# A change to a kernel

A Trainium2 kernel in raw Bass. Each change is traced through the code before it is run; then its result is given, and at the end why.

## The inputs

From the reference program:

~~~python
D_MODEL = 1024
BATCH = 1
SEQ = 256
DEPTH = 2
ATT_HEADS = 8
ATT_QK_DIM = 64
ATT_V_DIM = 2 * ATT_QK_DIM
ATT_QK_WIDTH = ATT_HEADS * 2 * ATT_QK_DIM
ATT_WIDTH = ATT_HEADS * ATT_V_DIM
ROPE_THETA = 10000.0
Q_BLOCK = 128
CONV_WIDTH = 1024
CONV_KERNEL = 31
DN_HEADS = 8
DN_HEAD_DIM = 128
DN_WIDTH = DN_HEADS * DN_HEAD_DIM
DN_SHORT_CONV = 4
DN_CHUNK = 64
N_BRANCHES = 3
RMS_EPS = 1e-6
LN_EPS = 1e-5
IN_WIDTHS = (ATT_QK_WIDTH, ATT_QK_WIDTH, ATT_WIDTH, ATT_WIDTH,
             2 * CONV_WIDTH, CONV_WIDTH,
             DN_WIDTH, DN_WIDTH, DN_WIDTH, DN_WIDTH, DN_HEADS, DN_HEADS,
             N_BRANCHES * D_MODEL)
IN_DIM = sum(IN_WIDTHS)
_first_inputs = first_inputs
_narrow_inputs = first_inputs
CTX_LEN = 256
GRID_W = 64
N_HEADS = 8
N_KV_HEADS = 2
KV_GROUP = N_HEADS // N_KV_HEADS
HEAD_DIM = 128
ATTN_WIDTH = N_HEADS * HEAD_DIM
KV_WIDTH = N_KV_HEADS * HEAD_DIM
ROPE_AXIS_DIM = HEAD_DIM // 2
HYENA_WIDTH = D_MODEL // 2
HYENA_PROJ = 3 * HYENA_WIDTH
def setup_inputs(seed=0):
    out = dict(first_inputs(seed))
    for name, value in second_inputs(seed + 1).items():
        if name != "x":
            out[name + "_2"] = value
    return out
def setup_inputs(seed=0):
    import zlib
    import numpy as np
    out = dict(_drawn_inputs(seed))
    spreads = {}
    factors = {'ctx_2': 5.777,
     'b_mod_2': 5.959,
     'norm_mix_2': 3.162,
     'q_norm_2': 8.0,
     'k_norm_2': 8.0,
     'conv_b_2': 8.0,
     'filt_b1_2': 3.381,
     'filt_b2_2': 4.342,
     'filt_freq_2': 6.013,
     'norm_ffn_2': 2.822}
    for name, (base, spread) in spreads.items():
        noise = np.random.default_rng([zlib.crc32(name.encode()), seed]).standard_normal(out[name].shape)
        drawn = base * np.exp(spread * noise) if base else spread * noise
        out[name] = jnp.asarray(drawn.astype(out[name].dtype))
    for name, factor in factors.items():
        out[name] = (out[name] * factor).astype(out[name].dtype)
    return out
~~~

## The kernel

This version passes the check below. Parts that the changes do not touch are left out, as marked.

~~~python
import math
import numpy as np
import concourse.bass as bass
from concourse import mybir
from contextlib import ExitStack
P = 128
D = 1024
KD = D // P
T = 256
NT = T // P
DEPTH = 2
HEADS = 8
QK_DIM = 64
CONV_K = 31
SHORT_K = 4
HY = 512
KH = HY // P
HY_TAPS = 3
D_FF = 2816
KF = D_FF // P
N_MOD = 6
# ... lines 22 to 29 stand in the diff
def constants():
    f = np.float64
# ... lines 32 to 52 left out
    rot2 = np.zeros((P, P))
# ... lines 54 to 58 left out
    half = P // 2
# ... lines 60 to 66 left out
    tt = np.linspace(0.0, 1.0, T)[:, None]
# ... lines 68 to 90 left out
    for name, v in (("lam_init", [0.8 - 0.6 * math.exp(-0.3 * l) for l in range(DEPTH)]),):
        c[name] = np.tile(np.array(v)[None], (P, 1))
# ... lines 93 to 100 stand in the diff
           "dn_conv_w": DEPTH * 24 * SHORT_K, "dn_a_log": DEPTH * HEADS, "dn_dt_bias": DEPTH * HEADS,
           "dn_norm_w": DEPTH, "final_norm_w": KD, "lam_qk": DEPTH * 4 * QK_DIM, "w_ba": DEPTH * KD * 16,
           "c": KD * 2, "b_mod": DEPTH * N_MOD * KD, "norm_mix": DEPTH * KD, "q_norm": DEPTH, "k_norm": DEPTH,
# ... lines 104 to 106 left out
def starts(widths):
    at, out = 0, {}
    for k, n in widths.items():
        out[k] = at
# ... lines 111 to 116 stand in the diff
LAG = 2
ATT_STEPS = 2 * HEADS
# ... lines 119 to 149 left out
def chunk_order():
    out = []
    for l in range(DEPTH):
# ... lines 153 to 159 stand in the diff
        add("cz", EARLY_CZ // 2, EARLY_CZ)
        out += sum(att_fill(l), []) + mods(l, "att") + whole(sum(delta_fill(l), []))
        add("dz", 0, 8)
# ... lines 163 to 165 left out
    for l in range(DEPTH):
        add = lambda name, a, b: out.extend((name, l, i) for i in range(a, b))
# ... lines 168 to 179 left out
ORDER = chunk_order()
MOD_TURNS = [("modt", l, i) for l in range(DEPTH) for i in range(MODS)]
CHUNK = {x: j for j, x in enumerate(ORDER)}
TAKEN = [x for x in ORDER if x[0] in ("ag", "cz", "c_out", "az", "a_out", "dz", "d_out", "w_out", "oa", "oh", "w_out2", "down")
         or (x[0] == "gu" and x[2] % 2)]
# ... lines 185 to 200 stand in the diff
    AX = mybir.AxisListType
# ... lines 202 to 224 stand in the diff
        at_l = sb("at_l", 2, 2)
        lam = sb("lam", 8)
        mod = sb("mod", DEPTH, N_MOD * KD, 2)
        mod_rows = sb("mod_rows", 2, 512)
        gains = sb("gains", 2, KD, 2)
# ... lines 230 to 240 left out
        pg = ctx.enter_context(nc.psum_tensor("pg", [P, 4, 512], F32))
        ps = ctx.enter_context(nc.psum_tensor("ps", [P, 4, 512], F32))
        ps_flat = ps[:, :, :].rearrange("p a b -> p (a b)")
# ... lines 244 to 249 stand in the diff
        ident, ones, eps6, eps5 = C("ident"), C("ones"), C("eps6"), C("eps5")
        tab = C("tab1").rearrange("p (a b) -> p a b", a=2)
        assert CONST_AT["ident"] >= 4 * HY
# ... lines 253 to 257 left out
        V = cut(big, 4096, NT, D)
        U = cut(big, 6144, KD, CONV_K - 1 + T)
        DN = cut(big, 8432, 24, T)
        raw = cut(big, 14576, 4, SHORT_K - 1 + T)
        CV = X[:, :, T:2 * T]
# ... lines 263 to 281 left out
        VX = cut(big, 10240, KH, 2 * T)
        hraw = cut(big, 12288, 4, T + 2)
        VTK = cut(big, 13320, 4, HY)
        AF = cut(big, 0, KF, 2 * T)
        MG2 = [cut(big, at, KH, 2 * T)[:, m, :] for at in (4096, 8192) for m in range(KH)]
        W4 = cut(at_buf, 0, 2 * HY)
        HQ = cut(at_buf, 1024, T)
        RR = cut(at_buf, 1280, 3, T)
# ... lines 290 to 301 stand in the diff
        HN_BASE2 = [8, 11]
        ROPE2 = [16, 21]
        IT2 = [[(h, s, b) for h in range(HEADS) for s in range(n) for b in range(NT)] for n in N_SEQ]
        IT2_BASE = [0, len(IT2[0])]
        DQ_N, DK_N, ATT_N, DO_N = range(4)
# ... lines 307 to 312 left out
        early = slice(CONST_AT[EARLY[0]], CONST_AT[EARLY[1]])
        block = ctx.enter_context(nc.Block())
        @block.sync
        def _(sp):
# ... lines 317 to 323 stand in the diff
                for s in range(RING):
                    sp.wait_ge(sem("slot_free"), (r - 1) * RING + (s + 1))
                    sp.dma_start(ring[:, s, :], w_stream[bass.ds(r * RING + s, 1), :, :].rearrange("o p n -> p (o n)"))\
                        .then_inc(sem(f"weights{s}"), 16)
        @block.gpsimd
        def _(pool):
            links = [0]
            def link(ins):
                links[0] += 1
                ins.then_inc(sem("pool_link"), 1)
# ... lines 334 to 340 stand in the diff
            def conv_gate(l):
                for m in range(KD):
# ... lines 343 to 363 left out
            pool.memset(raw[:, :, 0:SHORT_K - 1], 0.0).then_inc(sem("raw_pad"), 1)
            for l in range(DEPTH):
# ... lines 366 to 368 left out
                conv_gate(l)
                for m in range(KD):
# ... lines 371 to 381 stand in the diff
                for m in range(KD):
                    merge("d_out", l, m, False)
                add_to_x("w_out", l, T)
            pool.wait_ge(sem("norm_h"), 3 * KD)
            pool.memset(hraw[:, :, 0:1], 0.0)
            pool.memset(hraw[:, :, T + 1:T + 2], 0.0).then_inc(sem("hraw_pad"), 1)
            for l in range(DEPTH):
                n = N_TOK[l]
                for m in range(KD):
                    g, y = taken("oa", l, 2 * m), taken("oa", l, 2 * m + 1)
                    drained("oa", l, 2 * m + 1)
                    pool.tensor_tensor(MG2[m][:, 0:n], take[:, g, 0:n], take[:, y, 0:n], MUL).then_inc(sem("take_used"), 2)
                for m in range(KD):
                    g, y = taken("oh", l, 2 * m), taken("oh", l, 2 * m + 1)
                    drained("oh", l, 2 * m + 1)
# ... lines 397 to 401 left out
                    pool.tensor_tensor(AF[:, i, 0:n], AF[:, i, 0:n], take[:, taken("gu", l, 2 * i + 1), 0:n], MUL)\
                        .then_inc(sem("take_used"), 1)
# ... lines 404 to 416 stand in the diff
            def drain_fill(items):
                for name, l, i in items:
                    if name == "mod":
                        k = MODS * l + i
                        if k >= 2:
                            act.wait_ge(sem("drained"), CHUNK[MOD_TURNS[k - 2]] + 1)
                        act.activation(mod_rows[0:2, i % 2, :], ready(CHUNK[name, l, i])[0:2, :], ACT.Copy).then_inc(sem("drained"), 1)
                    elif name == "modt":
                        drain(CHUNK[name, l, i], mod[:, l, 4 * i:4 * i + 4, :].rearrange("p a b -> p (a b)"), n=8)
                    elif name in ("cz", "az", "dz"):
                        to_take(name, l, i, ACT.Silu)
                    elif name == "hy2":
                        hyena_in(l, i)
                    else:
# ... lines 431 to 436 stand in the diff
                act.activation(hraw[:, s0:s0 + ns, 1:T + 1],
                               ready(CHUNK["hy2", l, j])[:, 0:n].rearrange("p (s t) -> p s t", s=ns), ACT.Copy)\
                    .then_inc(sem("drained"), 1)
            def norm_square(i, m):
# ... lines 441 to 443 left out
                if i == 3:
                    act.wait_ge(sem("norm_h"), 2 * KD + m + 1)
# ... lines 446 to 448 left out
                act.activation(H[:, m, 0:n], X[:, m, 0:n], ACT.Square).then_inc(sem("norm_sq"), 1)
# ... lines 450 to 456 left out
            def updates(i, put):
                for m in range(KD + 2):
                    if m < KD:
                        put(m)
                    if m >= 2:
# ... lines 462 to 474 stand in the diff
                    .then_inc(sem("hn_sq"), 1)
            def hn_root(i, cols, scale):
                act.wait_ge(sem("hn_ss"), i + 1)
                if i >= 1:
                    act.wait_ge(sem("hn_done"), i)
# ... lines 480 to 484 left out
            def filter_spectrum(l):
                act.wait_ge(sem("kf_ready"), l + 1)
                act.activation(KFT, ps[:, :, :], ACT.Copy).then_inc(sem("kf_done"), 1)
            def attention_exp(l, it):
# ... lines 489 to 491 left out
                for m in range(2):
                    ins = act.activation(AT_S[:, i % 2, m * T:m * T + e], AT_S[:, i % 2, m * T:m * T + e], ACT.Exp,
                                         bias=at_m[:, i % 2, m:m + 1], accum_out=at_l[:, i % 2, m:m + 1])
# ... lines 495 to 517 left out
            def delta(l, u):
# ... lines 519 to 526 left out
                for p in range(4):
                    h, c = 2 * u + p // 2, p % 2
                    ins = act.activation(DT[:, p * P:(p + 1) * P], DT[:, p * P:(p + 1) * P], ACT.Exp,
                                         bias=NGC[:, c, h:h + 1])
# ... lines 531 to 534 left out
                for s in range(1, 7):
                    fill()
                    act.wait_ge(sem("d_x"), 6 * i + s)
                    act.activation(XS, ps[:, 1, :], ACT.Copy).then_inc(sem("d_xs"), 1)
# ... lines 539 to 542 left out
                act.activation(VN[:, 0:2 * P], ps[:, 2, 2 * P:4 * P], ACT.Copy).then_inc(sem("d_vn0"), 1)
                fill()
                act.wait_ge(sem("d_s"), i + 1)
                act.activation(S1, ps[:, 3, 0:2 * P].rearrange("p (a b) -> p a b", a=2), ACT.Copy).then_inc(sem("d_s1"), 1)
                fill()
                act.wait_ge(sem("d_v1"), i + 1)
                act.activation(VN[:, 2 * P:4 * P], ps[:, 0, 0:2 * P], ACT.Copy).then_inc(sem("d_vn1"), 1)
                fill()
                act.wait_ge(sem("d_o"), i + 1)
                act.activation(DN[:, 2 * u:2 * u + 2, :], ps[:, 1, :].rearrange("p (a b) -> p a b", a=2), ACT.Copy).then_inc(sem("d_out"), 1)
            act.dma_start(cst[:, early], consts[:, early]).then_inc(sem("loaded"), 16)
            act.dma_start(prm[:, :], params).then_inc(sem("loaded"), 16)
            act.dma_start(ANGI, pos).then_inc(sem("loaded"), 16)
            for m in range(KD):
# ... lines 557 to 562 stand in the diff
            act.wait_ge(sem("ang"), 2)
# ... lines 564 to 566 left out
            for l in range(DEPTH):
                for m in range(KD):
                    to_take("ag", l, 2 * m)
# ... lines 570 to 579 stand in the diff
                for j in range(24):
# ... lines 581 to 584 left out
                    drain(CHUNK["dn", l, j], raw[:, j % 4, SHORT_K - 1:])
                    if j >= 2:
                        dn_silu(j - 2)
                    if j == 1:
                        act.wait_ge(sem("ln_ss"), l + 1)
                        act.activation(rstd[:, 0:T], ps[:, 1, 0:T], ACT.Sqrt, bias=eps5, scale=1.0 / D).then_inc(sem("ln_rms"), 1)
                    if j == 7:
                        act.wait_ge(sem("ln_normed"), l + 1)
                        for m in range(KD):
                            act.activation(CV[:, m, :], CV[:, m, :], ACT.Silu, bias=PR("conv_ln_b", l * KD + m),
                                           scale=PR("conv_ln_w", l * KD + m)).then_inc(sem("ln_silu"), 1)
# ... lines 596 to 621 left out
                act.wait_ge(sem("d_out"), 4 * (l + 1))
                if l == DEPTH - 1:
                    act.dma_start(X[:, :, T:2 * T], ctxT).then_inc(sem("ctx_loaded"), 16)
                    act.dma_start(W4[0:64, :], fw4[0]).then_inc(sem("w4_loaded"), 16)
                hn_square(DN[:, 0:8, :])
# ... lines 627 to 632 stand in the diff
                        filter_sin(0, FILTER_1.index(i) - 1)
# ... lines 634 to 639 stand in the diff
            def attention2_exp(i, s):
                n = 2 * T if s == 0 else T
                act.wait_ge(sem("a2_max"), i + 1)
                act.activation(AT_S[:, i % 2, 0:n], ps[:, i % 2, 0:n], ACT.Exp, bias=at_m[:, i % 2, 0:1],
                               scale=P ** -0.5, accum_out=at_l[:, i % 2, 0:1]).then_inc(sem("a2_exp"), 1)
            def attention2_turned(i, s):
# ... lines 646 to 648 left out
                    act.wait_ge(sem("a2_o"), i - 1)
# ... lines 650 to 655 stand in the diff
                    ins = act.activation(take[:, q % 4, s * T:(s + 1) * T], src[:, s * T:(s + 1) * T], ACT.Copy,
                                         scale=mod[:, l, which * KD + m, s:s + 1])
                ins.then_inc(sem("drained"), 1)
            for l in range(DEPTH):
# ... lines 660 to 662 left out
                for j in range(8):
                    drain(CHUNK["q2", l, j], Q2_[:, j, 0:n], n=n)
                    if l == 0 and j == 3:
                        act.wait_ge(sem("drained"), CHUNK["q2", l, j] + 1)
# ... lines 667 to 670 left out
                act.wait_ge(sem("drained"), CHUNK["q2", l, 7] + 1)
                hn_square(Q2_[:, 4:8, :] if l == 0 else Q2_[:, :, 0:T])
                for j in range(2):
                    drain(CHUNK["k2", l, j], K2_[:, j, :], n=2 * T)
# ... lines 675 to 694 left out
                act.activation(VTK[:, 0:2 * ns, :], ps[:, 0:2 * ns, :], ACT.Copy).then_inc(sem("vt_done"), 1)
                drain_fill(next(gaps))
                for s in range(ns):
                    act.wait_ge(sem("vf_ready"), 2 * l + s + 1)
                    act.activation(VFT, ps[:, :, :], ACT.Copy).then_inc(sem("vf_done"), 1)
# ... lines 700 to 702 left out
                drain_fill([("oh", l, i) for i in range(2 * KD)])
                updates(ffn_norm[l], lambda m: gated("w_out2", l, m, 2))
                modulate(ffn_norm[l], l, 1)
# ... lines 706 to 711 stand in the diff
                    if l == 0 and i in FILTER_2[1:4]:
                        filter_sin(1, FILTER_2.index(i) - 1)
# ... lines 714 to 716 left out
            act.wait_ge(sem("norm_h"), 8 * KD)
            act.dma_start(out, H[:, :, 0:T]).then_inc(sem("stored"), 16)
            act.wait_ge(sem("stored"), 16)
        @block.vector
        def _(dve):
# ... lines 722 to 726 left out
            def within_pi(dst, arg, n, tmp, shift=0.0):
# ... lines 728 to 736 left out
                link(dve.scalar_tensor_tensor(dst, tmp, -c3, dst, MUL, ADD))
                if shift:
                    link(dve.tensor_scalar(dst, dst, shift, None, ADD))
# ... lines 740 to 758 stand in the diff
                link(dve.reciprocal(hn[:, 0:a * b], hn[:, 0:a * b]))
                dve.scalar_tensor_tensor(dst, dst, gain, hn[:, 0:a * b].rearrange("p (a b) -> p a b", a=a), MUL, MUL)\
                    .then_inc(sem("hn_done"), 1)
# ... lines 762 to 771 left out
            def sconv(l, j):
                dve.wait_ge(sem("drained"), CHUNK["dn", l, j] + 1)
# ... lines 774 to 896 left out
            def rope(i, qk, cos, sin):
# ... lines 898 to 903 left out
                dve.tensor_tensor(qk, cut(at_buf, 0, 2, T), cut(at_buf, 512, 2, T), ADD).then_inc(sem("rope"), 1)
            def modulation(l):
                dve.wait_ge(sem("drained"), CHUNK["modt", l, MODS - 1] + 1)
                link(dve.tensor_tensor(mod[:, l, :, :], mod[:, l, :, :], wide(PR("b_mod", l * N_MOD * KD, N_MOD * KD), 2), ADD))
                for which, gain in ((0, "norm_mix"), (1, "norm_ffn")):
                    at = (3 * which + 1) * KD
# ... lines 910 to 912 left out
            def filters(l):
                for k in range(3):
                    dve.wait_ge(sem("f_ready"), 3 * l + k + 1)
                    link(dve.tensor_scalar(RR[0:64, 1, :], ps[0:64, 1, 0:T], PR("filt_b", 3 * l + k)[0:64],
# ... lines 917 to 925 stand in the diff
                    norm(l, "norm_w", l * KD)
# ... lines 927 to 929 left out
                dve.scalar_tensor_tensor(CV, rep(ps[:, 0, 0:T], KD), -1.0 / D, CV, MUL, ADD).then_inc(sem("ln_centered"), 1)
                for j in range(24):
# ... lines 932 to 934 left out
                    if j == 1:
# ... lines 936 to 938 left out
                        dve.tensor_tensor(CV, CV, rep(rstd[:, 0:T], KD), MUL).then_inc(sem("ln_normed"), 1)
# ... lines 940 to 974 left out
            def hyena_conv(l, j):
# ... lines 976 to 978 left out
                dst = (X0, X1, VX)[j // 4][:, j % 4, 0:n].rearrange("p (s t) -> p s t", s=ns)
# ... lines 980 to 989 left out
            for l in range(DEPTH):
# ... lines 991 to 1015 left out
                for s in range(ns):
# ... lines 1017 to 1027 left out
                    dve.tensor_tensor(YFT[0:1, 2, :], VFT[0:1, 2, :], KFT[0:1, 2, :], MUL).then_inc(sem("y_done"), 1)
# ... lines 1029 to 1035 left out
                if l == 0:
                    dve.wait_ge(sem("norm_h"), KD * (ffn_norm[0] + 1))
                    modulation(1)
                    filters(1)
# ... lines 1040 to 1056 stand in the diff
            def chunk_halves(name, l, i, k, rhs, n, arrived=None):
                j = CHUNK[name, l, i]
                assert j == at["chunk"], (name, l, i)
                at["chunk"] += 1
                if j >= 4:
                    pe.wait_ge(sem("drained"), j - 3)
                for c in range(k):
# ... lines 1064 to 1075 stand in the diff
                ins.then_inc(sem("chunk_ready"), 1)
            def turn_rows(l, i):
                j = CHUNK["modt", l, i]
                assert j == at["chunk"]
                at["chunk"] += 1
                pe.wait_ge(sem("drained"), max(CHUNK["mod", l, i] + 1, j - 3))
                for q in range(4):
                    ins = pe.transpose(pg[:, j % 4, 2 * q:2 * q + 2], mod_rows[0:2, i % 2, q * P:(q + 1) * P], ident[0:2, 0:2])
                ins.then_inc(sem("chunk_ready"), 1)
            def normed(i):
                def wait(c):
                    pe.wait_ge(sem("norm_h"), KD * i + c + 1)
                return wait
            def joined(name, l, step):
                def wait(c):
                    pe.wait_ge(sem("take_used"), TAKE[name, l, step * c + 1] + 1)
# ... lines 1092 to 1105 left out
            def halves_of(name, l, i):
# ... lines 1107 to 1117 left out
                k, src = {"oa": (KD, Q2_), "oh": (KH, X0)}[name] if i % 2 else (KD, H)
                return chunk_halves(name, l, i, k, rows_of(src, N_TOK[l]), N_TOK[l])
            def filter_step(l, step):
                if step < 3:
                    if step == 0:
                        lhsT, rhs = PR("filt_w1", l * 64, 64)[0:33], C("zT")[0:33]
                        if l == 0:
                            pe.wait_ge(sem("hn_rms"), HN_BASE1(1) + DO_N + 1)
                        else:
                            pe.wait_ge(sem("norm_rms"), ffn_norm[0] + 1)
                    else:
                        lhsT, rhs = PR(f"filt_w{step + 1}", l * 64, 64)[0:64], HQ[0:64, :]
                        pe.wait_ge(sem("f_sin"), 3 * l + step)
                    pe.matmul(ps[0:64, 1, 0:T], lhsT, rhs, start=True, stop=True).then_inc(sem("f_ready"), 1)
                elif step == 3:
                    pe.wait_ge(sem("f_sin"), 3 * l + 3)
                    pe.wait_ge(sem("w4_loaded"), 16 * (l + 1))
                    for half in range(2):
                        for tt in range(NT):
                            ins = pe.matmul(ps[:, 2 * half + tt, :], HQ[0:64, tt * P:(tt + 1) * P],
                                            W4[0:64, half * HY:(half + 1) * HY], start=True, stop=True)
                    ins.then_inc(sem("h4_ready"), 1)
                else:
# ... lines 1141 to 1148 stand in the diff
            def norm(i):
                n = N_NORM[i]
# ... lines 1151 to 1161 left out
            def rot(i, table, qk):
                if i >= 2:
                    pe.wait_ge(sem("rope"), i - 1)
                pe.matmul(ps[:, 2 + i % 2, :], table, qk, start=True, stop=True).then_inc(sem("rot"), 1)
            def tokens_first(name, l, i, w, tt, n, freed=0):
                j = CHUNK[name, l, i]
                assert j == at["chunk"]
                at["chunk"] += 1
# ... lines 1170 to 1178 stand in the diff
                i = 2 * HEADS * l + it
                h, b = it // 2, it % 2
# ... lines 1181 to 1206 left out
            def delta_gates(l):
                pe.wait_ge(sem("hn_rms"), HN_BASE1(l) + DK_N + 1)
# ... lines 1209 to 1216 stand in the diff
                for c in range(NT):
                    ins = pe.matmul(ps[:, 1, c * HEADS:(c + 1) * HEADS], C("until"), G[:, c, :], start=True, stop=True)
# ... lines 1219 to 1221 left out
            def delta(l, u):
# ... lines 1223 to 1229 left out
                if u == 0:
                    pe.wait_ge(sem("hn_rms"), HN_BASE1(l) + ATT_N + 1)
                else:
                    pe.wait_ge(sem("d_out"), i)
# ... lines 1234 to 1301 left out
            for l in range(DEPTH):
                hx = rows_of(H, T)
                for i in range(16):
# ... lines 1305 to 1315 stand in the diff
                ins.then_inc(sem("ln_mean"), 1)
                pe.wait_ge(sem("drained"), CHUNK["qk", l, 15] + 1)
# ... lines 1318 to 1320 left out
                for i in range(24):
# ... lines 1322 to 1326 left out
                    if i == 20:
                        pe.wait_ge(sem("hn_rms"), HN_BASE1(l) + DQ_N + 1)
                        head_norm(HN_BASE1(l) + DK_N, 2048)
                    chunk("dn", l, i, KD, hx, T)
                    if i == 1:
                        pe.wait_ge(sem("ln_sq"), l + 1)
# ... lines 1333 to 1386 left out
            for l in range(DEPTH):
# ... lines 1388 to 1395 left out
                chunk("k2", l, 0, KD, rows_of(H, 2 * T), 2 * T)
                if l == 0:
# ... lines 1398 to 1406 stand in the diff
                for j in range(EARLY_HY):
                    fill([("hy2", l, j)])
                    for jj in ROPES_AFTER[j]:
                        if jj == 0:
                            pe.wait_ge(sem("hn_done"), i + 2)
# ... lines 1412 to 1466 left out
def lay_out(inp):
# ... lines 1468 to 1470 left out
    w1, w2 = [tiles_of(w) for w in a["w_in"]], [tiles_of(w) for w in a["w_in_2"]]
# ... lines 1472 to 1479 left out
    def chunk_tiles(name, l, i):
# ... lines 1481 to 1483 left out
        if name in single1:
            return w1[l](single1[name] + i * P)
# ... lines 1486 to 1492 stand in the diff
            return []
        if name == "v2":
# ... lines 1495 to 1503 left out
    at = 0
    for name, l, i in ORDER:
        own = chunk_tiles(name, l, i)
# ... lines 1507 to 1511 left out
    def put(name, at, cols):
        cols = np.asarray(cols)
# ... lines 1514 to 1547 left out
    cst = np.zeros((P, N_CONST), np.float32)
# ... lines 1549 to 1561 left out
def kernel(**inputs):
# ... lines 1563 to 1566 left out
    args = [nc.dram_tensor(f"in_{n}_dram", v.shape, mybir.dt.from_np(v.dtype), kind="ExternalInput").ap()
            for n, v in arrays.items()]
    args.append(nc.dram_tensor("out_0_dram", (P, KD, T), mybir.dt.float32, kind="ExternalOutput").ap())
# ... lines 1570 to 1573 left out
~~~

## The check

Each version is built for the chip and then run in the instruction-level simulator with its race detector on. The run must end, and the outputs must be finite and agree with the reference within bounds. A version can fail by a data race, a semaphore race, a deadlock, NaN or inf, wrong values, a read of memory that it has not written, or a refusal by the build. The simulator fills memory that was never written with NaN and refuses most reads of bytes that still belong to an earlier tile.

## Change 1, to the kernel above

~~~diff
--- before.py
+++ after.py
@@ -22,8 +22,11 @@
 N_FFT = 2 * T
 NEG = -1.0e30
 TWO_PI = 2.0 * math.pi
-TILES = 32
-RING = 3
+TILES = 16
+RING = 4
+HIGHS = 32
+PIECE = 8
+LEAD = 16
 AQ, AK, AV, AZ, GLU, CZ, DQ, DK, DV, DZ, DB, GATE = (
     0, 1024, 2048, 3072, 4096, 6144, 7168, 8192, 9216, 10240, 11264, 11280)
 Q2, K2, V2, HY2, G2 = 0, 1024, 1280, 1536, 3072
@@ -93,8 +96,8 @@
     return c
 CONST_W = {"until": P, "later": P, "causal1": T, "levels": 7 * P, "rot1": P, "tab1": 2 * T,
            "ident": P, "ones": P, "eps6": 1, "eps5": 1, "half_pi": 1, "lam_init": DEPTH, "inv1": 1,
-           "rot2": P, "cos2": T, "sin2": T, "zT": T, "decay": NT * HY,
-           "dft_fwd": NT * N_FFT, "dft_bwd": NT * N_FFT, "idft": 4 * T}
+           "rot2": P, "cos2": T, "sin2": T, "zT": T, "dft_fwd": NT * N_FFT, "idft": 4 * T,
+           "decay": NT * HY, "dft_bwd": NT * N_FFT}
 EARLY = ("ident", "rot2")
 PARAM_W = {"norm_w": DEPTH * KD, "attn_subln_w": DEPTH, "conv_dw_w": DEPTH * KD * CONV_K,
            "conv_dw_b": DEPTH * KD, "conv_ln_w": DEPTH * KD, "conv_ln_b": DEPTH * KD,
@@ -111,6 +114,7 @@
         at += n
     return out, at
 CONST_AT, N_CONST = starts(CONST_W)
+N_KEPT = CONST_AT["decay"]
 PARAM_AT, N_PARAM = starts(PARAM_W)
 def spread(items, points):
     return [items[len(items) * k // points:len(items) * (k + 1) // points] for k in range(points)]
@@ -153,7 +157,7 @@
         add = lambda name, a, b: out.extend((name, l, i) for i in range(a, b))
         add("ag", 0, 16)
         add("qk", 0, 16)
-        add("v", 0, 4)
+        add("v", 0, 8)
         add("dn", 0, 24)
         add("cz", 0, EARLY_CZ // 2)
         out += mods(l, "gates")
@@ -185,16 +189,47 @@
 TAKE = {x: q for q, x in enumerate(TAKEN)}
 def n_tiles(name, i):
     if name == "v":
-        return 4 * KD if i % 2 == 0 else 0
+        return 2 * KD if i % 2 == 0 else 0
     if name == "v2":
         return 2 * KD if i == 0 else 0
     if name == "oh" and i % 2:
         return KH
     return {"down": KF, "mod": 4 * KD, "modt": 0}.get(name, KD)
+def is_split(name, i):
+    if name in ("c_out", "a_out", "d_out", "oa", "oh"):
+        return i % 2 == 0
+    return name not in ("mod", "modt", "w_out", "w_out2", "down")
+def piece_table():
+    ends, readers, pieces, starts_ = [], [], [], []
+    t = s = 0
+    for j, (name, l, i) in enumerate(ORDER):
+        starts_.append((t, s))
+        n = n_tiles(name, i)
+        if is_split(name, i):
+            last = j + {"v": 1, "v2": 3}.get(name, 0) if n else j
+            a = 0
+            while a < n:
+                m = min(PIECE, n - a, TILES - (t + a) % TILES, HIGHS - (s + a) % HIGHS)
+                end = s + a + m - HIGHS
+                pieces.append((t + a, m, (s + a) % HIGHS, readers[end - 1] if end > 0 else None, s + a))
+                a += m
+            readers += [last] * n
+            s += n
+        t += n
+        ends.append(s)
+    out, j = [], 0
+    for t, m, place, reader, at in pieces:
+        while at >= ends[j] + LEAD or (reader is not None and reader >= j):
+            j += 1
+        out.append((t, m, place, reader, j))
+    return out, starts_
+PIECES, CHUNK_AT = piece_table()
+PIECE_OF = {t: p for p, (t, m, place, reader, j) in enumerate(PIECES)}
 N_TILES = sum(n_tiles(name, i) for name, l, i in ORDER)
 N_LOADS = -(-N_TILES // (TILES * RING)) * RING
 def build(nc, w_stream, params, fw4, pos, xT, ctxT, consts, out):
     F32 = mybir.dt.float32
+    F32R = mybir.dt.float32r
     I32 = mybir.dt.int32
     ALU = mybir.AluOpType
     ACT = mybir.ActivationFunctionType
@@ -202,23 +237,31 @@
     MUL, ADD, SUB, MAX = ALU.mult, ALU.add, ALU.subtract, ALU.max
     ctx = ExitStack()
     with ctx:
+        START = {}
         def sb(name, *shape, dt=F32):
+            START[name] = nc.sbuf_base
             return ctx.enter_context(nc.sbuf_tensor(name, [P, *shape], dt))
         made = {}
         def sem(name):
             if name not in made:
                 made[name] = ctx.enter_context(nc.semaphore(name))
             return made[name]
+        def typed(name, other, *shape):
+            return nc.alloc_sbuf_tensor_at(name, [P, *shape], F32R, offset=other)
         ring = sb("ring", RING, TILES * P)
-        cst = sb("cst", N_CONST)
+        ring_lo = typed("ring_lo", START["ring"], RING, TILES * P)
+        ring_hi = sb("ring_hi", HIGHS * P, dt=F32R)
+        cst = sb("cst", N_KEPT)
         prm = sb("prm", N_PARAM)
         X = sb("X", KD, 2 * T)
         H = sb("H", KD, 2 * T)
+        HL = typed("HL", START["H"], KD, 2 * T)
+        HH = sb("HH", KD, 2 * T, dt=F32R)
         rstd = sb("rstd", 2 * T)
         take = sb("take", 4, 2 * T)
-        sq = sb("sq", 2048)
         hn = sb("hn", 2048)
         at_buf = sb("at_buf", 3072)
+        sq = at_buf[:, 1024:3072]
         big = sb("big", 15616)
         ba = sb("ba", 9, 2 * HEADS)
         at_m = sb("at_m", 2, 2)
@@ -244,6 +287,7 @@
         def C(name, at=0, n=None):
             a = CONST_AT[name] + at
             return cst[:, a:a + (n or CONST_W[name])]
+        DECAY, DFT_BWD = hn[:, 0:NT * HY], hn[:, NT * HY:NT * (HY + N_FFT)]
         def PR(name, at=0, n=1):
             a = PARAM_AT[name] + at
             return prm[:, a:a + n]
@@ -290,12 +334,13 @@
         KFT = cut(cst, 0, 4, HY)
         PROD = cut(at_buf, 0, 2, HY)
         VFT = hn[:, :].rearrange("p (a b) -> p a b", a=4)
-        YFT = sq[:, :].rearrange("p (a b) -> p a b", a=4)
+        YFT = sq.rearrange("p (a b) -> p a b", a=4)
         ANGI = cut(at_buf, 0, T).bitcast(I32)
         POSF = cut(at_buf, 256, T)
         N_TOK = [2 * T, T]
         N_SEQ = [2, 1]
         N_NORM = [T, T, T, 2 * T, 2 * T, 2 * T, T, T]
+        SPLIT_NORMS = [0, 1, 3, 4, 5, 6]
         mix_norm = [3, 5]
         ffn_norm = [4, 6]
         HN_BASE1 = lambda l: 4 * l
@@ -317,7 +362,7 @@
             sp.dma_start(X[:, :, 0:T], xT).then_inc(sem("x_loaded"), 16)
             for s in range(RING):
                 sp.dma_start(ring[:, s, :], w_stream[s]).then_inc(sem(f"weights{s}"), 16)
-            first, after = slice(0, CONST_AT["tab1"]), slice(early.stop, N_CONST)
+            first, after = slice(0, CONST_AT["tab1"]), slice(early.stop, N_KEPT)
             sp.dma_start(cst[:, first], consts[:, first]).then_inc(sem("tables"), 16)
             sp.dma_start(cst[:, after], consts[:, after]).then_inc(sem("tables"), 16)
             with sp.Fori(1, N_LOADS // RING) as r:
@@ -334,7 +379,18 @@
                 pool.wait_ge(sem("pool_link"), links[0])
             def taken(name, l, i):
                 return TAKE[name, l, i] % 4
+            split = [0]
+            def ahead(j):
+                while split[0] < len(PIECES) and PIECES[split[0]][4] <= j:
+                    t, n, place, reader, step = PIECES[split[0]]
+                    split[0] += 1
+                    cols = slice(t % TILES * P, (t % TILES + n) * P)
+                    slot = t // TILES % RING
+                    pool.wait_ge(sem("high_ready"), split[0])
+                    pool.tensor_tensor(ring_lo[:, slot, cols], ring[:, slot, cols],
+                                       ring_hi[:, place * P:(place + n) * P].bitcast(F32), SUB).then_inc(sem("low_ready"), 1)
             def drained(name, l, i):
+                ahead(CHUNK[name, l, i])
                 pool.wait_ge(sem("drained"), CHUNK[name, l, i] + 1)
             def zero_conv_pad():
                 pool.memset(U[:, :, 0:CONV_K - 1], 0.0).then_inc(sem("conv_pad"), 1)
@@ -371,11 +427,13 @@
                     times_z("cz", l, m, CV)
                 for m in range(KD):
                     merge("c_out", l, m, True)
+                ahead(CHUNK["az", l, 2])
                 pool.wait_ge(sem("hn_done"), HN_BASE1(l) + ATT_N + 1)
                 for m in range(KD):
                     times_z("az", l, m, QK)
                 for m in range(KD):
                     merge("a_out", l, m, False)
+                ahead(CHUNK["dz", l, 3])
                 pool.wait_ge(sem("hn_done"), HN_BASE1(l) + DO_N + 1)
                 for m in range(KD):
                     times_z("dz", l, m, DN)
@@ -404,13 +462,27 @@
                 add_to_x("down", l, n)
         @block.scalar
         def _(act):
+            split = [0]
+            def ahead(j):
+                while split[0] < len(PIECES) and PIECES[split[0]][4] <= j:
+                    t, n, place, reader, step = PIECES[split[0]]
+                    split[0] += 1
+                    cols = slice(t % TILES * P, (t % TILES + n) * P)
+                    slot = t // TILES % RING
+                    act.wait_ge(sem(f"weights{slot}"), 16 * (t // TILES // RING + 1))
+                    if reader is not None:
+                        act.wait_ge(sem("chunk_ready"), reader + 1)
+                    act.activation(ring_hi[:, place * P:(place + n) * P], ring[:, slot, cols], ACT.Copy)\
+                        .then_inc(sem("high_ready"), 1)
             def ready(j):
+                ahead(j)
                 act.wait_ge(sem("chunk_ready"), j + 1)
                 return pg[:, j % 4, :]
             def drain(j, dst, func=ACT.Copy, n=T):
                 act.activation(dst, ready(j)[:, 0:n], func).then_inc(sem("drained"), 1)
             def to_take(name, l, i, func=ACT.Copy, n=T):
                 q = TAKE[name, l, i]
+                ahead(CHUNK[name, l, i])
                 if q >= 4:
                     act.wait_ge(sem("take_used"), q - 3)
                 drain(CHUNK[name, l, i], take[:, q % 4, 0:n], func, n)
@@ -431,6 +503,7 @@
                         to_take(name, l, i, ACT.Copy if i % 2 else ACT.Sigmoid, N_TOK[l] if name in ("oa", "oh") else T)
             def hyena_in(l, j):
                 n, ns = N_TOK[l], N_SEQ[l]
+                ahead(CHUNK["hy2", l, j])
                 if 12 * l + j >= 2:
                     act.wait_ge(sem("hconv"), 12 * l + j - 1)
                 s0 = (j % 2) * 2
@@ -462,13 +535,20 @@
                         norm_square(i, m - 2)
                 norm_root(i)
             def modulate(i, l, which):
+                n = N_NORM[i]
                 act.wait_ge(sem("mod_done"), l + 1)
-                for k in range(KD):
-                    act.wait_ge(sem("normed"), KD * (i - 3) + k + 1)
-                    for s in range(N_NORM[i] // T):
-                        ins = act.activation(H[:, k, s * T:(s + 1) * T], H[:, k, s * T:(s + 1) * T], ACT.Identity,
-                                             bias=mod[:, l, 3 * which * KD + k, s:s + 1], scale=gains[:, which, k, s:s + 1])
-                    ins.then_inc(sem("norm_h"), 1)
+                for k in range(KD + 1):
+                    if k < KD:
+                        act.wait_ge(sem("normed"), KD * (i - 3) + k + 1)
+                        for s in range(n // T):
+                            ins = act.activation(H[:, k, s * T:(s + 1) * T], H[:, k, s * T:(s + 1) * T], ACT.Identity,
+                                                 bias=mod[:, l, 3 * which * KD + k, s:s + 1], scale=gains[:, which, k, s:s + 1])
+                        ins.then_inc(sem("h_whole"), 1)
+                    if k:
+                        high_part(i, k - 1)
+            def high_part(i, k):
+                act.wait_ge(sem("h_whole"), KD * SPLIT_NORMS.index(i) + k + 1)
+                act.activation(HH[:, k, 0:N_NORM[i]], H[:, k, 0:N_NORM[i]], ACT.Copy).then_inc(sem("h_high"), 1)
             def hn_square(src):
                 a, b = src.shape[1], src.shape[2]
                 act.activation(sq[:, 0:a * b].rearrange("p (a b) -> p a b", a=a), src, ACT.Square)\
@@ -557,6 +637,9 @@
                 norm_square(0, m)
             act.wait_ge(sem("loaded"), 48)
             norm_root(0)
+            ahead(0)
+            for k in range(KD):
+                high_part(0, k)
             act.activation(sc[:, :, :], PR("c", 0, 2 * KD), ACT.Silu).then_inc(sem("silu_c"), 1)
             act.wait_ge(sem("ang"), 1)
             act.activation(tab[:, 1, :], POSF, ACT.Sin)
@@ -570,10 +653,10 @@
                     to_take("ag", l, 2 * m + 1, ACT.Sigmoid)
                 for j in range(16):
                     drain(CHUNK["qk", l, j], QK[:, j, :])
-                for j in range(4):
-                    drain(CHUNK["v", l, j], V[:, j % 2, (j // 2) * 512:(j // 2 + 1) * 512], n=512)
+                for j in range(8):
+                    drain(CHUNK["v", l, j], V[:, j % 2, (j // 2) * T:(j // 2 + 1) * T])
                 act.wait_ge(sem("ln_centered"), l + 1)
-                act.activation(sq[:, :].rearrange("p (a b) -> p a b", a=KD), CV, ACT.Square).then_inc(sem("ln_sq"), 1)
+                act.activation(sq.rearrange("p (a b) -> p a b", a=KD), CV, ACT.Square).then_inc(sem("ln_sq"), 1)
                 def dn_silu(j):
                     act.wait_ge(sem("sconv"), 24 * l + j + 1)
                     act.activation(DN[:, j, :], DN[:, j, :], ACT.Silu).then_inc(sem("dn_silu"), 1)
@@ -627,6 +710,9 @@
                 drain_fill([("dz", l, m) for m in range(2)])
                 hn_root(HN_BASE1(l) + DO_N, 2048, 1.0 / P)
                 drain_fill([("dz", l, m) for m in range(2, KD)])
+                if l == DEPTH - 1:
+                    act.wait_ge(sem("hn_done"), HN_BASE1(l) + DO_N + 1)
+                    act.dma_start(hn[:, :], consts[:, N_KEPT:]).then_inc(sem("filter_tables"), 16)
                 for i in range(2 * KD):
                     drain_fill([("d_out", l, i)])
                     if l == DEPTH - 1 and i in FILTER_1[1:4]:
@@ -634,6 +720,9 @@
                     if l == DEPTH - 1 and i == 14:
                         filter_spectrum(0)
                 updates(l + 1, lambda m: to_take("w_out", l, m))
+                if l == 0:
+                    for k in range(KD):
+                        high_part(1, k)
             for m in range(KD):
                 norm_square(3, m)
             norm_root(3)
@@ -650,6 +739,7 @@
                 act.activation(AT_T[:, i % 2, 0:n], ps[:, 2, 0:n], ACT.Copy).then_inc(sem("a2_turned"), 1)
             def gated(name, l, m, which):
                 q = TAKE[name, l, m]
+                ahead(CHUNK[name, l, m])
                 act.wait_ge(sem("take_used"), q - 3)
                 src = ready(CHUNK[name, l, m])
                 for s in range(N_SEQ[l]):
@@ -706,6 +796,7 @@
                 if l == 0:
                     act.wait_ge(sem("hyena"), N_SEQ[0])
                     act.dma_start(W4[0:64, :], fw4[1]).then_inc(sem("w4_loaded"), 16)
+                    act.dma_start(hn[:, :], consts[:, N_KEPT:]).then_inc(sem("filter_tables"), 16)
                 for i in range(KF):
                     drain(CHUNK["gu", l, 2 * i], AF[:, i, 0:n], ACT.Silu, n)
                     to_take("gu", l, 2 * i + 1, n=n)
@@ -740,19 +831,26 @@
                 lim = 3.1415925
                 return dve.tensor_scalar(dst, dst, lim, -lim, ALU.min, MAX)
             def norm(i, gain, at, dst=None):
-                dst = H if dst is None else dst
                 n = N_NORM[i]
                 dve.wait_ge(sem("norm_rms"), i + 1)
                 link(dve.reciprocal(rstd[:, 0:n], rstd[:, 0:n]))
                 for k in range(KD):
-                    dve.scalar_tensor_tensor(dst[:, k, 0:n], X[:, k, 0:n], PR(gain, at + k), rstd[:, 0:n], MUL, MUL)\
-                        .then_inc(sem("norm_h"), 1)
+                    dve.scalar_tensor_tensor((H if dst is None else dst)[:, k, 0:n], X[:, k, 0:n], PR(gain, at + k),
+                                             rstd[:, 0:n], MUL, MUL).then_inc(sem("h_whole" if i in SPLIT_NORMS else "norm_h"), 1)
+                if i in SPLIT_NORMS:
+                    low_part(i)
+            def low_part(i):
+                n = N_NORM[i]
+                for k in range(KD):
+                    dve.wait_ge(sem("h_high"), KD * SPLIT_NORMS.index(i) + k + 1)
+                    dve.tensor_tensor(HL[:, k, 0:n], H[:, k, 0:n], HH[:, k, 0:n].bitcast(F32), SUB).then_inc(sem("norm_h"), 1)
             def norm_over(i):
                 n = N_NORM[i]
                 dve.wait_ge(sem("norm_rms"), i + 1)
                 link(dve.reciprocal(rstd[:, 0:n], rstd[:, 0:n]))
                 for k in range(KD):
                     dve.tensor_tensor(H[:, k, 0:n], X[:, k, 0:n], rstd[:, 0:n], MUL).then_inc(sem("normed"), 1)
+                low_part(i)
             def head_norm(i, dst, gain):
                 a, b = dst.shape[1], dst.shape[2]
                 dve.wait_ge(sem("hn_rms"), i + 1)
@@ -917,9 +1015,10 @@
                                            PR("filt_freq", 3 * l + k)[0:64], ADD, MUL))
                     within_pi(RR[0:64, 0, :], RR[0:64, 1, :], T, RR[0:64, 2, :]).then_inc(sem("f_arg"), 1)
                 dve.wait_ge(sem("h4_ready"), l + 1)
+                dve.wait_ge(sem("filter_tables"), 16 * (l + 1))
                 for half in range(2):
                     ins = dve.tensor_tensor(VTK[:, 2 * half:2 * half + 2, :], ps[:, 2 * half:2 * half + 2, :],
-                                            C("decay").rearrange("p (a b) -> p a b", a=NT), MUL)
+                                            DECAY.rearrange("p (a b) -> p a b", a=NT), MUL)
                 ins.then_inc(sem("h4_done"), 1)
             for l in range(DEPTH):
                 if l:
@@ -1040,17 +1139,29 @@
             norm(7, "norm_final", 0)
         @block.tensor
         def _(pe):
-            at = {"tile": 0, "free": 0, "chunk": 0}
-            def tile(n=1):
+            at = {"tile": 0, "free": 0, "chunk": 0, "split": 0, "raw": False}
+            def tile(n=1, split=False):
                 t = at["tile"]
                 at["tile"] += n
                 load, off = divmod(t, TILES)
-                if off == 0:
+                if not split and (off == 0 or not at["raw"]):
                     pe.wait_ge(sem(f"weights{load % RING}"), 16 * (load // RING + 1))
                 assert off + n <= TILES
+                if t in PIECE_OF:
+                    pe.wait_ge(sem("low_ready"), PIECE_OF[t] + 1)
                 if off + n == TILES:
                     at["free"] += 1
-                return ring[:, load % RING, off * P:(off + n) * P]
+                at["raw"] = not split
+                cols = slice(off * P, (off + n) * P)
+                if not split:
+                    return ring[:, load % RING, cols]
+                place = at["split"] % HIGHS
+                at["split"] += n
+                return ring_hi[:, place * P:(place + n) * P], ring_lo[:, load % RING, cols]
+            def parts(out, a, b, start, stop):
+                first = pe.matmul(out, a[0], b[0], start=start, stop=False)
+                pe.matmul(out, a[1], b[0], start=False, stop=False)
+                return first, pe.matmul(out, a[0], b[1], start=False, stop=stop)
             def chunk(name, l, i, k, rhs, n, arrived=None):
                 for half in chunk_halves(name, l, i, k, rhs, n, arrived):
                     pass
@@ -1064,12 +1175,15 @@
                     freed = at["free"]
                     if arrived:
                         arrived(c)
-                    if name == "mod":
+                    first = None
+                    if is_split(name, i):
+                        first, ins = parts(pg[:, j % 4, 0:n], tile(split=True), (HH[:, c, 0:n], HL[:, c, 0:n]), c == 0, c == k - 1)
+                    elif name == "mod":
                         ins = pe.matmul(pg[0:2, j % 4, :], sc[:, c, :], tile(4), start=c == 0, stop=c == k - 1)
                     else:
                         ins = pe.matmul(pg[:, j % 4, 0:n], tile(), rhs(c), start=c == 0, stop=c == k - 1)
-                    if freed and c < k - 1:
-                        ins.then_inc(sem("slot_free"), freed)
+                    if freed and (first or c < k - 1):
+                        (first or ins).then_inc(sem("slot_free"), freed)
                         at["free"] -= freed
                     if c == k // 2 - 1:
                         yield
@@ -1141,8 +1255,8 @@
                     pe.wait_ge(sem("h4_done"), l + 1)
                     for ft in range(4):
                         for q in range(4):
-                            table = "dft_fwd" if q < 2 else "dft_bwd"
-                            ins = pe.matmul(ps[:, ft, :], C(table, (q % 2) * N_FFT + ft * P, P), VTK[:, q, :], start=q == 0, stop=q == 3)
+                            table = C("dft_fwd") if q < 2 else DFT_BWD
+                            ins = pe.matmul(ps[:, ft, :], table[:, (q % 2) * N_FFT + ft * P:(q % 2) * N_FFT + (ft + 1) * P], VTK[:, q, :], start=q == 0, stop=q == 3)
                     ins.then_inc(sem("kf_ready"), 1)
             def rows_of(buf, n):
                 return lambda c: buf[:, c, 0:n]
@@ -1170,9 +1284,10 @@
                 if j >= 4:
                     pe.wait_ge(sem("drained"), j - 3)
                 for k in range(KD):
-                    ins = pe.matmul(pg[:, j % 4, 0:n], H[:, k, tt * P:(tt + 1) * P], w[k], start=k == 0, stop=k == KD - 1)
+                    t = slice(tt * P, (tt + 1) * P)
+                    first, ins = parts(pg[:, j % 4, 0:n], (HH[:, k, t], HL[:, k, t]), w[k], k == 0, k == KD - 1)
                     if freed and k == 0:
-                        ins.then_inc(sem("slot_free"), freed)
+                        first.then_inc(sem("slot_free"), freed)
                         at["free"] -= freed
                 ins.then_inc(sem("chunk_ready"), 1)
             def attention_scores(l, it):
@@ -1209,8 +1324,9 @@
                 for c in range(NT):
                     for k in range(KD):
                         a = (l * KD + k) * 16
-                        ins = pe.matmul(ps[:, 0, c * 16:(c + 1) * 16], H[:, k, c * P:(c + 1) * P], PR("w_ba", a, 16),
-                                        start=k == 0, stop=k == KD - 1)
+                        for part, src in enumerate((HH, HL)):
+                            ins = pe.matmul(ps[:, 0, c * 16:(c + 1) * 16], src[:, k, c * P:(c + 1) * P].bitcast(F32), PR("w_ba", a, 16),
+                                            start=k + part == 0, stop=k + part == KD)
                 ins.then_inc(sem("ba_ready"), 1)
                 fill([("cz", l, m) for m in range(EARLY_CZ // 2)] + mods(l, "gates"))
                 pe.wait_ge(sem("g_done"), l + 1)
@@ -1305,11 +1421,11 @@
                     chunk("ag", l, i, KD, hx, T, normed(l) if i == 0 else None)
                 for i in range(16):
                     chunk("qk", l, i, KD, hx, T)
-                for half in range(2):
+                for part in range(4):
                     freed = at["free"]
-                    w = [tile(4) for k in range(KD)]
+                    w = [tile(2, split=True) for k in range(KD)]
                     for tt in range(NT):
-                        tokens_first("v", l, 2 * half + tt, w, tt, 512, freed if tt == 0 else 0)
+                        tokens_first("v", l, 2 * part + tt, w, tt, T, freed if tt == 0 else 0)
                 pe.wait_ge(sem("conv_done"), KD * (l + 1))
                 for m in range(KD):
                     ins = pe.matmul(ps[:, 0, 0:T], ones, CV[:, m, :], start=m == 0, stop=m == KD - 1)
@@ -1398,9 +1514,10 @@
                     pe.wait_ge(sem("hn_rms"), i)
                 head_norm(i, 2048)
                 chunk("k2", l, 1, KD, rows_of(H, 2 * T), 2 * T)
-                w = [tile(2) for k in range(KD)]
+                freed = at["free"]
+                w = [tile(2, split=True) for k in range(KD)]
                 for tt in range(4):
-                    tokens_first("v2", l, tt, w, tt, 2 * P)
+                    tokens_first("v2", l, tt, w, tt, 2 * P, freed if tt == 0 else 0)
                     if tt == 1:
                         pe.wait_ge(sem("hn_rms"), i + 1)
                         head_norm(i + 1, 1024)
@@ -1486,7 +1603,7 @@
         if name in single2:
             return w2[l](single2[name] + i * P)
         if name == "v":
-            return [] if i % 2 else [t for k in zip(*(w1[l](AV + m * 512 + j * P) for j in range(4))) for t in k]
+            return [] if i % 2 else [t for k in zip(*(w1[l](AV + m * 2 * P + j * P) for j in range(2))) for t in k]
         if name == "mod":
             return [t for k in zip(*(rest[name, l](i * 512 + j * P) for j in range(4))) for t in k]
         if name == "modt":
~~~

### Trace

1. Hunks in order.
- Constants: TILES 32 to 16, RING 3 to 4, plus HIGHS, PIECE, LEAD.
- Constant table: `decay` and `dft_bwd` go last, outside `N_KEPT`.
- `v` becomes 8 chunks, 2*KD tiles on even ones.
- `is_split`, `piece_table`: static schedule of high/low splitting.
- SBUF: `ring_lo` over `ring`, `ring_hi`, `HL` over `H`, `HH`, and `sq` moved into `at_buf[:, 1024:3072]`.
- DECAY and DFT_BWD live in `hn`.
- sync: the table DMA ends at `N_KEPT`.
- Pool: `ahead`, waits `high_ready`, increments `low_ready`.
- ACT: `ahead`, waits `weights{slot}` and `chunk_ready`, increments `high_ready`; also `high_part`, `modulate` and the `filter_tables` DMAs.
- DVE: `low_part`, `h_whole`, `h_high`.
- PE: `tile(split)`, `parts`, new `slot_free` placement, v and v2 loops, gates from HH and HL.
- lay_out: the v tile order.

2. Space. `ring` goes from 3*32*512 = 49152 bytes to 4*16*512 = 32768, and `ring_hi` adds 16384: equal. `cst` loses 2048 columns (8192 bytes), `sq` loses 8192, `HH` adds 8*512*4 = 16384. Net growth is zero, so nothing overflows.

3. Are the F32R operands legal? ACT writes `ring_hi` and `HH`, Pool and DVE write `ring_lo` and `HL`, all in SBUF. Pool touches no PSUM. The matmuls in `parts` take F32R on both sides, and the gate matmul bitcasts to F32 to meet an F32 `w_ba`. The Trainium skill states no rule on float32r matmul pairing that these break.

4. Who fills `hn` with the tables? `consts[:, N_KEPT:]` is 1024 + 1024 = 2048 columns, the width of `hn`. ACT issues the first DMA after `hn_done` reaches the DO_N count. DVE waits `filter_tables` 16*(l+1) before DECAY, and PE reads DFT_BWD after `h4_done`, which follows it. The first `hn_root` of the second model comes on ACT after `filter_spectrum(0)`, which waits `kf_ready`. Closed for layer 0.

5. H handshake. Norm 0: DVE increments `h_whole` 8 times, ACT `high_part(0,k)` waits k+1 and increments `h_high`, and DVE `low_part` waits k+1 and increments `norm_h`. Norm 3 has SPLIT_NORMS index 2: waits start at 17, with `h_whole` then at 16 from norms 0 and 1. Norms 2 and 7 increment `norm_h` directly, so KD*i stays right.

6. `sq` in `at_buf`. HQ and RR (columns 1024 to 2048) now overlap `sq`. `filter_step` 0 waits `hn_rms` of DO_N for l=0, so PE has read `sq` by then. The layouts of AT_S, DT and XS and their waits are left out; no verdict rests on them.

7. Start of the split. `ends[0]` = 8, so pieces at 0, 8 and 16 satisfy at < 24 and get step 0. ACT's `ahead(0)` waits `weights0` and `weights1` at 16, both preloaded. Pool enters through `drained`, whose `ahead` precedes its wait, and PE chunk 0 needs `low_ready` 1. The first trip runs.

8. Can ACT wait for weights that need ACT's own progress? The step is chosen in split tiles: `while at >= ends[j] + LEAD`, where `ends` holds `s`, which grows only for split chunks. The load waited for is counted in all tiles: `act.wait_ge(sem(f"weights{slot}"), 16 * (t // TILES // RING + 1))`. Unsplit chunks between them make the raw distance larger than LEAD.

9. Take the end of layer 0 in the first model. ACT drains `d_out` 0..15, then `updates(l + 1, ...)` drains `w_out` 0..7 and the `mod` and `modt` chunks 10 and 11, then layer 1 drains `ag`. Drains follow ORDER since `drained` is counted by chunk. Even `d_out` is split, 8 tiles; odd `d_out` is unsplit, 8; `w_out` is unsplit, 8 each.
Let S be the split count after `d_out` 14. Then `ends` is S-16 at `d_out` 10 and 11, S-8 at 12 and 13, S from 14 through `w_out` 7. The first `ag` piece of layer 1 has at = S. At `d_out` 11, S >= S-16+16 holds, so j moves on; at `d_out` 12, S >= S+8 is false. The place's old reader ends at split index S+8-32 = S-24, an earlier chunk. So this piece has step j = CHUNK of `d_out` 12.

10. Raw distance. Let E be the tile count after `d_out` 12. Then come 13, 14 and 15 (24 tiles), `w_out` (64) and two `mod` chunks (64): the piece starts at T = E+152. Its load L has 16L = T or T-8, all counts being multiples of 8. The sync loop issues load L=4r+s after `slot_free` reaches (r-1)*4+s+1 = L-3, so loads 0..L-4 must be consumed, that is tiles below 16(L-3) = E+104 or E+96.

11. How far can PE go? ACT meets this piece in `to_take("d_out", l, 12)`, where `ahead(CHUNK[...])` runs before the drain, so `drained` stands at j. PE chunk J has `pe.wait_ge(sem("drained"), j - 3)` for its own index, so J <= j+3, which is `d_out` 15. That consumes at most E+24 tiles, below E+96. The `slot_free` increment would come even later, on a following chunk's matmul.
So ACT waits for load L, SP waits for `slot_free`, PE waits for `drained`, and only ACT increments that. Pool cannot help, as it waits on `high_ready` and `drained`. The cycle is closed on every schedule.

12. Does another path break it? The static loads are only the first four, and later ones go strictly in order on SP. ACT is one program-order stream, so its drain cannot pass the wait. No.

13. The same shape recurs later. With 44 `gu` chunks followed by `down` at 8*22 = 176 unsplit tiles, the first `q2` piece of layer 1 gets the step of `gu` 42, yet its load lies 184 tiles beyond that chunk, against 64 tiles of ring. The `mod` chunks of 32 raw tiles may even block sooner; their grouping is left out.

14. Remaining places. `slot_free` on `first` is sound: `freed` is read before `tile`, and matmuls complete in order. For `v`, the layout gives pairs per k over 256 columns and PE takes `tile(2)` for 8 k, four parts: consistent. The DMA of `hn` in the second model follows `hyena` at N_SEQ[0], after VFT's readers.

15. Weighing. The certain fault is the circular wait of ACT, SP and PE, at the latest at `d_out` 12 of layer 0. A race through `sq` in `at_buf` before that is possible but rests on unseen lines, and a build refusal over float32r is less likely. The forecast is a deadlock.

Verdict before the run: it deadlocks (chance of passing: 4 in 100).

### Result

The version was refused by the build.

~~~text
AssertionError: SBUF tensor ring_lo_49 offset=1121 not aligned to 32
  line 1687, in kernel: build(nc, *args)
  line 252, in build: ring_lo = typed("ring_lo", START["ring"], RING, TILES * P)
  line 250, in typed: return nc.alloc_sbuf_tensor_at(name, [P, *shape], F32R, offset=other)
~~~

## Trying a fix

The message says that `ring_lo` was placed at offset 1121, which is not a multiple of 32. The changed `sb` stores `nc.sbuf_base` before `sbuf_tensor` allocates, so `START["ring"]` is a raw cursor: 1121 = 35*32 + 1. The allocator likely rounds up to 1152 for `ring` itself. An alias has to start exactly there, so the stored value must be rounded. Doing it in `sb` serves `START["H"]` too. Steps 8 to 13 hold as a second fault: a piece's step ignores raw tiles. Load L needs `slot_free` at L-3, so tiles below 16*(L-3) consumed, and up to 16 more, since `v` signals only after its whole group. `piece_table` must therefore delay the step until chunk j ends at 16*(L-2) or later.

~~~diff
--- before.py
+++ after.py
@@ -201,5 +201,5 @@
     return name not in ("mod", "modt", "w_out", "w_out2", "down")
 def piece_table():
-    ends, readers, pieces, starts_ = [], [], [], []
+    ends, used, readers, pieces, starts_ = [], [], [], [], []
     t = s = 0
     for j, (name, l, i) in enumerate(ORDER):
@@ -218,7 +218,9 @@
         t += n
         ends.append(s)
+        used.append(t)
     out, j = [], 0
     for t, m, place, reader, at in pieces:
-        while at >= ends[j] + LEAD or (reader is not None and reader >= j):
+        while (at >= ends[j] + LEAD or (reader is not None and reader >= j)
+               or (t // TILES - RING + 2) * TILES > used[j]):
             j += 1
         out.append((t, m, place, reader, j))
@@ -240,5 +242,5 @@
         START = {}
         def sb(name, *shape, dt=F32):
-            START[name] = nc.sbuf_base
+            START[name] = -(-nc.sbuf_base // 32) * 32
             return ctx.enter_context(nc.sbuf_tensor(name, [P, *shape], dt))
         made = {}
~~~

Rounding gives both aliases an aligned start, equal to their tensors' own if the allocator rounds the same way. A delayed piece never passes its own chunk, because that chunk ends beyond 16*L, so the circular wait of ACT, SP and PE opens. New risks are a later step that Pool reaches only behind a left-out wait, a second refusal over float32r operands, and a race on `sq` inside `at_buf`. Together these weigh about as much as success. Chance of passing: 45 in 100.

The patched version failed with a semaphore race.

~~~text
SemaphoreRace: The program ends on core 0 but no engine of the core is ordered after these semaphore increments. Wait for each on core 0 before the program ends (a plain Pool drain also waits for Pool's own DMAs):
  semaphore $103 weights2: SP (I-99) (incremented it to 1280)
  semaphore $104 weights3: SP (I-109) (incremented it to 1280)
~~~

### A second try, on top of the first

The first try's two faults are gone: the build takes `ring_lo`, and the run reaches the program's end. A third one that they hid now shows. The stream holds 5088 tiles: 2304 for the first model, 768 for `mod`, 2016 for the second. At `TILES` 16 that is 318 loads, 0 to 317, but `N_LOADS` rounds up to `RING` = 4, which gives 320. SP therefore issues loads 318 and 319 into slots 2 and 3. They raise `weights2` and `weights3` to 80*16 = 1280, and no tile makes ACT or PE wait for them. The old 32*3 = 96 divided 5088 exactly, so the new sizes set it off. Some engine has to wait for both increments; SP, which issued them, can do so after its loop without holding up another engine's reads.

~~~diff
--- before.py
+++ after.py
@@ -373,4 +373,6 @@
                     sp.dma_start(ring[:, s, :], w_stream[bass.ds(r * RING + s, 1), :, :].rearrange("o p n -> p (o n)"))\
                         .then_inc(sem(f"weights{s}"), 16)
+            for s in range(RING):
+                sp.wait_ge(sem(f"weights{s}"), 16 * (N_LOADS // RING))
         @block.gpsimd
         def _(pool):
~~~

Each slot gets one preload and 79 loop loads, so every `weights` semaphore ends at 1280 and SP's four waits are met. The two named increments are then ordered before the end, and the message names no other semaphore. The padding loads already completed, so no deadlock is added. What remains is the comparison of values, which a fault reported at the end may have hidden: float32r rounding, or the padding of a table. That is the smaller weight. Chance of passing: 85 in 100.

The patched version passed the check.

The run confirms the build, the end and the values; the patched version was not run on a chip. It cures both reported faults and gives up no part of the change; the waits for slots 0 and 1 may be redundant. That "two faults are gone" is unproven: no run showed the hang, and the `piece_table` hunk was never tested alone. The 5088 tiles rest partly on left-out lines; 1280 confirms only 320 loads.

## Why change 1 failed

The deciding rule comes from the message: a tensor placed by hand needs an offset that meets the builder's alignment (here 32). The kernel before the change placed none by address in the printed lines. What left the base off that boundary is not printed. The rounded address must also be the one that `ring` receives, because Pool writes the low parts there and `slot_free` frees both together. That `nc.sbuf_tensor` rounds alike is not printed, but the passing run fits it.

The second message gives another rule: some engine must be ordered after each DMA's semaphore increment before the program ends. Before the change the loads came out even, if the recount of the tiles holds, so the last load of each slot carried tiles that PE waited for. Rounding `N_LOADS` up to whole rounds of `RING` now adds loads that nothing reads.

On a chip. The build refuses this version, so no program exists and nothing reaches a chip.

The trace in hindsight. The fault was missed in steps 2 and 3. Step 2 summed sizes, and step 3 asked only about engine, memory and dtype. Neither tested `offset=other`, and no step visited `START[name] = nc.sbuf_base`.

Printed code cast doubt on it. The widths in `CONST_W` before `decay` are multiples of 8 except 1, 1, 1, 2 and 1. `N_KEPT` therefore leaves 6 modulo 8, and `cst` ends 24 bytes past a multiple of 32 relative to its start. That bears on `START["prm"]` and not on `START["ring"]`, since `ring` is allocated before `cst`. Nothing printed makes `nc.sbuf_base` a rounded value.

Step 10 followed the loads only as far as the ring's reuse. No step compared the last load with the last tile, which would have shown the loads that nobody waits for.

The hang of steps 8 to 12 was never run without the hunk against it. Its numbers recount: the piece at E+152 needs tiles below E+96 or E+104 consumed, while PE reaches at most E+24. It stays likely, though the order after `dz` was inferred from the ACT loops. Step 15 is false: it called the hang the certain fault, although the build stops first, and considered a refusal only over float32r and not over the offset.

To carry over. When a change places a second tensor over an existing one by address, check that the recorded address is the one the first tensor really receives, and that it meets the builder's alignment (here 32). A base read before the allocation guarantees neither. When it resizes a ring, also check that the last loads, padding included, are waited for.
